# A change to a kernel

A Trainium2 kernel in Tile. Each change is traced through the code before it is run; then its result is given, and at the end why.

## The inputs

From the reference program:

~~~python
D_MODEL = 1024
BATCH = 1
SEQ = 512
DEPTH = 1
CTX_LEN = 256
GRID_W = 64
N_MOD = 6
ADA_SCALE = 0.5
LN_EPS = 1e-5
DN_ALPHA = (2 * DEPTH) ** 0.25
DN_BETA = (8 * DEPTH) ** -0.25
SSD_HEADS = 8
SSD_HEAD_DIM = 64
SSD_INNER = SSD_HEADS * SSD_HEAD_DIM
SSD_GROUPS = 2
SSD_STATE = 128
SSD_CONV = 3
SSD_CHUNK = 128
SSD_XBC = SSD_INNER + 2 * SSD_GROUPS * SSD_STATE
RWKV_HEADS = 4
RWKV_HEAD_DIM = 64
RWKV_WIDTH = RWKV_HEADS * RWKV_HEAD_DIM
RWKV_DECAY_LORA = 64
RWKV_ICLR_LORA = 64
RWKV_GATE_LORA = 128
RWKV_COLS = 3 * RWKV_WIDTH + 2 * RWKV_DECAY_LORA + 2 * RWKV_ICLR_LORA + RWKV_GATE_LORA
RWKV_LNX_EPS = 64e-5
GLA_HEADS = 4
GLA_KEY_DIM = 32
GLA_VAL_DIM = 64
GLA_K_WIDTH = GLA_HEADS * GLA_KEY_DIM
GLA_V_WIDTH = GLA_HEADS * GLA_VAL_DIM
GLA_GATE_LORA = 16
GLA_GATE_NORMALIZER = 16.0
GLA_CHUNK = 16
MIX_WIDTH = SSD_INNER + RWKV_WIDTH + GLA_V_WIDTH
N_EXPERTS = 64
TOP_K = 8
N_GROUPS = 8
TOPK_GROUPS = 4
EXPERT_DIM = 256
SHARED_DIM = 256
ROUTED_SCALE = 2.5
def setup_inputs(seed=0):
    out = dict(first_inputs(seed))
    for name, value in second_inputs(seed + 1).items():
        if name != "x":
            out[name + "_2"] = value
    return out
def setup_inputs(seed=0):
    import zlib
    import numpy as np
    out = dict(_drawn_inputs(seed))
    spreads = {}
    factors = {'ssd_conv_b': 3.512,
     'ssd_d': 3.195,
     'rwkv_w2': 3.695,
     'rwkv_a0': 6.4,
     'rwkv_kk': 2.67,
     'rwkv_lnx_w': 3.084,
     'rwkv_lnx_b': 4.662,
     'gla_norm_w': 2.88,
     'g_subln_2': 3.53,
     'g_ffn_2': 2.874,
     'g_final_2': 2.796}
    for name, (base, spread) in spreads.items():
        noise = np.random.default_rng([zlib.crc32(name.encode()), seed]).standard_normal(out[name].shape)
        drawn = base * np.exp(spread * noise) if base else spread * noise
        out[name] = jnp.asarray(drawn.astype(out[name].dtype))
    for name, factor in factors.items():
        out[name] = (out[name] * factor).astype(out[name].dtype)
    return out
~~~

## The kernel

This version passes the check below. Parts that the changes do not touch are left out, as marked.

~~~python
import math
from collections import deque
from contextlib import ExitStack
import numpy as np
import concourse.bacc as bacc
import concourse.bass as bass
import concourse.tile as tile
from concourse import mybir
from concourse._compat import with_exitstack
from concourse.bass_utils import run_bass_kernel_spmd
F32 = mybir.dt.float32
F32R = mybir.dt.float32r
# ... lines 13 to 16 left out
OP = mybir.AluOpType
# ... lines 18 to 20 left out
P = 128
D = 1024
KT = D // P
T = 512
TC = 256
TA = T + TC
NT = T // P
NTA = TA // P
NCH = TA // 64
BACK = (3, 2, 1, 0)
NX, NS, NP = 4, 8, 26
# ... lines 32 to 66 left out
RMS_EPS = 1e-6
NEG = -1e30
PICKED = -2e30
def bc(ap, n):
    return ap.unsqueeze(len(ap.shape)).to_broadcast(list(ap.shape) + [n])
CH = 64 * 64 + 64
class Kernel:
    def __init__(self, ctx, tc, I, out, dbg=None):
        self.ctx, self.tc, self.nc, self.I, self.out = ctx, tc, tc.nc, I, out
        self.dbg = dbg
        self.nacc = 4
    def dump(self, name, ap):
        if self.dbg is not None:
            self.dbg(self.nc, name, ap)
    def pool(self, name, bufs=1, space=None, ctx=None, side=None):
        kw = {"space": space} if space is not None else {}
        if side is not None:
            kw["side"] = side
        if space != DRAM:
            kw["reuse_waits"] = "tile"
        return (ctx or self.ctx).enter_context(self.tc.tile_pool(name=name, bufs=bufs, **kw))
    def acc(self, name):
        return self.ps.tile([P, 512], F32, tag="acc", name=name, bufs=self.nacc)
    def sm(self, name):
        return self.ps.tile([P, 512], F32, tag="sm", name=name, bufs=4)
    def split(self, h, l, src):
        nc = self.nc
        nc.scalar.copy(h, src)
        nc.vector.tensor_tensor(l, src, h.bitcast(F32), OP.subtract)
    def mm3(self, out, ah, al, bh, bl, start, stop):
        mm = self.nc.tensor.matmul
        mm(out, ah, bh, start=start, stop=False)
        mm(out, ah, bl, start=False, stop=False)
        mm(out, al, bh, start=False, stop=stop)
    def rstd(self, out, var, scale, eps):
        nc = self.nc
        p, n = var.shape[0], var.free_size()
        nc.vector.tensor_scalar(out, var, scale, eps, OP.mult, OP.add)
        nc.gpsimd.tensor_tensor(out, out, self.mhalf[:p, :n], OP.pow)
# ... lines 106 to 147 left out
        def rest(pool):
            nc.sync.dma_start(c, self.I["mconsts"])
            nc.sync.dma_start(self.prow, self.I["prow"].to_broadcast([P, NPR]))
            lf = pool.tile([P, 2 * 2 * 64], F32, name="levf", bufs=1)
            nc.sync.dma_start(lf, self.I["levels"])
            nc.gpsimd.tensor_copy(self.lev.rearrange("p a b c -> p (a b c)"), lf)
# ... lines 154 to 160 left out
        pm = self.sm(f"adap{i}")[:4, :256]
        for k0 in range(0, KT, 4):
            h, l = [w.tile([P, 4, 256], F32R, tag=x, name=f"ada{x}{i}{k0}", bufs=2) for x in "hl"]
# ... lines 164 to 172 left out
        dst = (self.sh1 if i < 4 else self.sc1)[:, :, i % 4 * 2:i % 4 * 2 + 2]
# ... lines 174 to 177 left out
        V = nc.vector
        which, cols = i // 4, slice(i % 4 * 256, i % 4 * 256 + 256)
        src = slice((8 + i) * 256, (9 + i) * 256)
# ... lines 181 to 184 left out
        acc = self.ada.tile([P, 256], F32, tag="acc", name=f"adas{i}", bufs=2)
# ... lines 186 to 191 left out
        def end():
            pm = self.sm(f"adap{i}")[:1, :256]
            nc.tensor.matmul(pm, self.ones[:, :1], acc, start=True, stop=True)
            if which == 2:
                V.scalar_tensor_tensor(m, m, 1.0, pm, OP.add, OP.add)
            else:
                V.tensor_tensor(m, m, pm, OP.add)
            nc.sync.dma_start(self.mods[which:which + 1, cols], m)
        return end
    def make_u(self, rest, prep, each):
        nc, I = self.nc, self.I
        V, G = nc.vector, nc.gpsimd
        up = self.up
        self.uh = up.tile([P, KT, TA], F32R, name="uh")
        self.ul = up.tile([P, KT, TA], F32R, name="ul")
# ... lines 207 to 217 left out
                def load(t):
                    src = I["ctx"][0, t * P:(t + 1) * P, :] if t < 2 else I["x"][0, (t - 2) * P:(t - 1) * P, :]
                    nc.sync.dma_start(lns[t], src)
# ... lines 221 to 231 left out
                        uf = lp.tile([P, 512], F32, tag="uf", name=f"uf{k}_{t0}")[:, :w]
# ... lines 233 to 254 left out
        h = self.wp.tile([P, KT, 272], F32R, tag="wh", name=name + "h")[:, :, :n]
        l = self.wp.tile([P, KT, 272], F32R, tag="wl", name=name + "l")[:, :, :n]
# ... lines 257 to 275 left out
        pm = self.acc(name)[:, :n] if out is None else out
# ... lines 277 to 281 left out
        nc, I = self.nc, self.I
# ... lines 283 to 298 left out
        first = []
# ... lines 300 to 432 left out
        V = nc.vector
        nm = [P, NTA, 16]
        tile_ = lambda n: self.ms.tile(nm, F32, name=n)
        dt, la, acs, tot, eacs, dend, etot = self.sd = [tile_(n) for n in ("dt", "la", "acs", "tot", "eacs", "dend", "etot")]
        tmp = dend
        V.scalar_tensor_tensor(tmp, self.dtt, -1.0, self.dtt, OP.mult, OP.max)
        nc.scalar.activation(tmp, tmp, AF.Exp, scale=-1.0)
        nc.scalar.activation(tmp, tmp, AF.Ln, bias=1.0)
# ... lines 441 to 460 left out
        V, G = nc.vector, nc.gpsimd
# ... lines 462 to 464 left out
        s2 = self.pool("ssd2", bufs=2, ctx=cx)
# ... lines 466 to 523 left out
            y = s2.tile([P, 8, 64], F32, tag="ys", name=f"ys{t}", bufs=1)
# ... lines 525 to 539 left out
    def rms_groups(self, pool, dst, y, group, w, tag, gate=None):
# ... lines 541 to 546 left out
        ss = pool.tile([P, g], F32, tag=tag + "s", name=tag + "s")
# ... lines 548 to 555 left out
    def gla_prep(self, d):
        nc = self.nc
        V, G = nc.vector, nc.gpsimd
# ... lines 559 to 582 left out
        if d == 1:
            E = gt("gE")
# ... lines 585 to 613 left out
        V = nc.vector
# ... lines 615 to 629 left out
        V, G = nc.vector, nc.gpsimd
# ... lines 631 to 695 left out
        nc, I = self.nc, self.I
        V, G = nc.vector, nc.gpsimd
# ... lines 698 to 711 left out
            V.tensor_scalar(self.bh, pc[:, PC["w0"]:PC["w0"] + 8], 0.5, None, OP.mult)
# ... lines 713 to 729 left out
            def first(d, n):
                ready[d, n] = self.rwkv_first(d, ORDER[d][n], n)
# ... lines 732 to 741 left out
        V = nc.vector
# ... lines 743 to 772 left out
        V, G = nc.vector, nc.gpsimd
        nb = self.r2.tile([P, 16, 16], F32, tag="nb", name=f"nb{n}", bufs=1)
        vt = self.r2.tile([P, 16, 16], F32, tag="vt", name=f"vt{n}", bufs=1)
        tmp = self.r2.tile([P, 16, 16], F32, tag="nt", name=f"nt{n}", bufs=1)
# ... lines 777 to 789 left out
    def rwkv_prep(self, d, t):
        nc = self.nc
        V, G = nc.vector, nc.gpsimd
# ... lines 793 to 795 left out
        N = 2 * P
        ts_ = slice(t * P, t * P + N)
# ... lines 798 to 813 left out
        L, E = one("L"), one("E")
# ... lines 815 to 838 left out
        PR = r2.tile([P, 2, 2, N], F32, tag=f"PR{d}", name=f"PR{d}{t}")
# ... lines 840 to 855 left out
    def rwkv_step(self, d, t, n, ready):
        nc = self.nc
        V, G = nc.vector, nc.gpsimd
# ... lines 859 to 861 left out
        ps = lambda name: self.rps(d, f"{name}{d}{t}")
        isx = t >= 2
        half = [slice(0, 64), slice(64, 128)]
# ... lines 865 to 869 left out
        def each(out, lhsT, rhs, at=range(8)):
# ... lines 871 to 873 left out
        of = lambda ap: (lambda c, s: ap[c, s])
# ... lines 875 to 878 left out
        for a0, a1 in ((0, 2), (2, 3)):
            pk = [ps(f"tk{a0}{h}")[:, :(a1 - a0) * 256].rearrange("p (a s k) -> p a s k", a=a1 - a0, s=4) for h in range(2)]
            for a_ in range(a0, a1):
                for i in range(2):
                    for m in range(2):
                        for c in half:
                            at = slice(i * P + c.start, i * P + c.stop)
                            for h in range(2):
                                src = qd[half[h], a_, m, at] if a_ < 2 else PR[half[h], m, 0, at]
# ... lines 888 to 959 left out
    def rwkv_chain(self, d, t, S, MG, dC, Yt):
        nc = self.nc
        V = nc.vector
        mm = nc.tensor.matmul
        half = [slice(0, 64), slice(64, 128)]
        ps = lambda name: self.rps(d, f"{name}{d}{t}")
# ... lines 966 to 990 left out
        V, G = nc.vector, nc.gpsimd
# ... lines 992 to 1020 left out
    def transpose_split(self, h, l, srcs):
# ... lines 1022 to 1025 left out
        for k0 in range(0, KT, per):
            pt = self.sm("tsp")
# ... lines 1028 to 1032 left out
    def rowvec(self, pool, name, ap):
        t = pool.tile([P, ap.shape[-1]], F32, name=name)
        self.nc.sync.dma_start(t, ap.to_broadcast([P, ap.shape[-1]]))
        return t
    def normalize(self, pool, dst, src, w, b, tag):
        V = self.nc.vector
# ... lines 1039 to 1041 left out
    def grans(self, pool, raws, parts, new=True):
# ... lines 1043 to 1046 left out
    def granule(self, kind, dt, n, name):
        q = self.free[kind]
        q.append(q.popleft())
        pool, tag = q[-1]
        return pool.tile([P, 2048], dt, tag=tag, name=name + kind, bufs=1)[:, :n]
    def load(self, src, name):
        raw = self.granule("r", F32, src.shape[-1], name)
        self.loaded = self.nc.sync.dma_start(raw, src).ins
        return raw, name
    def parts(self, loaded):
        raw, name = loaded
        h, l = [self.granule(k, F32R, raw.shape[-1], name) for k in "hl"]
        self.split(h, l, raw)
        return h, l
    def gran(self, src, name):
        return self.parts(self.load(src, name))
    def mix_out(self, cx, shared, begin):
        nc, I = self.nc, self.I
        V, G = nc.vector, nc.gpsimd
        hp = self.hp = self.pool("hp", ctx=cx)
# ... lines 1067 to 1072 left out
        def load(g):
            w[g] = self.load(I["w_out1_pack"][:, g * 2048:(g + 1) * 2048], f"wo{g}")
        def parts(g):
            w[g] = self.parts(w[g])
# ... lines 1077 to 1080 left out
            g1b = rp.tile([P, D], F32, tag="gate", name="g1b")
# ... lines 1082 to 1089 left out
        def out(t, g):
            gs = slice(g * 256, g * 256 + 256)
            pm = self.acc(f"wo{g}{t}")[:, :256]
            for k in range(KT):
                c = slice(k * 256, k * 256 + 256)
                self.mm3(pm, yT[t][0][:, k], yT[t][1][:, k], w[g][0][:, c], w[g][1][:, c], k == 0, k == KT - 1)
            tm = r2.tile([P, 256], F32, tag="mt", name=f"mt{g}{t}")
            V.tensor_tensor(tm, pm, tensors["g1b"][:, gs], OP.mult)
            V.scalar_tensor_tensor(self.x[:, t, gs], self.x[:, t, gs], ALPHA, tm, OP.mult, OP.add)
        hs = [None] * NT
        def norm(t):
# ... lines 1101 to 1109 left out
        def gate():
            self.g2b = rp.tile([P, D], F32, tag="gate", name="g2b1")
# ... lines 1112 to 1117 left out
    def route(self, t, r2, rb, rh, rl):
        V = self.nc.vector
        E = 64
        pm = self.sm(f"rt{t}")[:, :E]
# ... lines 1122 to 1159 left out
        rest = r2.tile([P, NX], F32, tag="wr", name=f"wr{t}")
        self.weight_parts(lambda i: self.tok[:, t, :, i], wts[:, :NX], rest)
    def weight_parts(self, part, wts, rest):
        V = self.nc.vector
# ... lines 1164 to 1168 left out
    def select(self, pool, dst, wt, places, toks, name):
        nc = self.nc
        n = wt.shape[-1]
        ps = self.sm(name)[:, :4 * n].rearrange("p (e a) -> p e a", e=n)
# ... lines 1173 to 1194 left out
    def down(self, name, g2, ep, hid, put, py=(), first=True, last=True):
        nc = self.nc
        h2, l2 = [g.rearrange("p (k n) -> p k n", k=2) for g in g2]
        pt = self.sm(name + "ht")[:, :256].rearrange("p (k t) -> p k t", k=2)
        for k in range(2):
            nc.tensor.transpose(pt[:, k], hid[:, k * P:(k + 1) * P], self.ident)
        th = ep.tile([P, 2, P], F32R, tag="th", name=name + "th")
        tl = ep.tile([P, 2, P], F32R, tag="tl", name=name + "tl")
        self.split(th, tl, pt)
        py = list(py)
        for half in range(2):
            if first:
                py.append(self.acc(name + f"y{half}"))
            hs = slice(half * 512, half * 512 + 512)
            for k in range(2):
                self.mm3(py[half], th[:, k], tl[:, k], h2[:, k, hs], l2[:, k, hs], first and k == 0, last and k == 1)
            if last:
                put(half, py[half])
        return py
    def moe(self):
        nc, I = self.nc, self.I
        V, G = nc.vector, nc.gpsimd
        E = 64
        self.hrows = self.dram.tile([T, D], F32, name="hrows")
        self.yrows = [self.dram.tile([T, D], F32, name=f"yrows{i}") for i in range(2)]
        cx = self.mcx = ExitStack()
# ... lines 1221 to 1232 left out
        with ExitStack() as c2:
# ... lines 1234 to 1243 left out
            sums, idx, ahead = [], {}, []
            static = lambda e: (lambda t: self.place[:, t, e:e + 1], lambda t: self.tok[:, t, e:e + 1])
            rank = lambda c: (lambda t: self.places[:, t, c:c + 1], lambda t: self.toks[:, t, c:c + 1])
            second = (lambda t: self.place2[:, t:t + 1], lambda t: self.toks[:, t, :1])
# ... lines 1248 to 1257 left out
            def begin():
                find(0)
                self.gather(xg[0], idx[0][0])
                find(1)
# ... lines 1262 to 1265 left out
            def putter(name, end):
                yo = []
                def put(half, py):
                    if half == 0:
                        yo.append(es.tile([P, D], F32, tag="yo", name="yo" + name))
                    hs = slice(half * 512, half * 512 + 512)
# ... lines 1272 to 1275 left out
            src = lambda w: [w[:, i * 2048:(i + 1) * 2048] for i in range(3)]
            with ExitStack() as c3:
                sh = []
# ... lines 1279 to 1282 left out
                def shared(t):
                    rows = slice(t * P, (t + 1) * P)
                    nc.sync.dma_start(self.yrows[1][rows, :], self.x[:, t])
                    def end(y):
                        nc.sync.dma_start(self.yrows[0][rows, :], y)
# ... lines 1288 to 1295 left out
            xg.append(ep.tile([P, D], F32, name="xg1", bufs=1))
# ... lines 1297 to 1337 left out
    def ordered(self, sp):
        E = 64
# ... lines 1340 to 1353 left out
    def order(self, pool):
        nc = self.nc
        V = nc.vector
        E = 64
        ps = self.sm("cnt")
# ... lines 1359 to 1377 left out
        po = self.sm("ord").rearrange("p (w t e) -> p w t e", w=2, t=NT)
        for w, src in enumerate((self.place, self.wts)):
            pt = self.sm(f"ot{w}")
# ... lines 1381 to 1405 left out
        rest = pool.tile([P, NT, E], F32, name="wrest")
# ... lines 1407 to 1415 left out
    def combine(self, loaded, done):
        nc = self.nc
        V, G = nc.vector, nc.gpsimd
        with self.mcx as cx:
# ... lines 1420 to 1422 left out
            ys = [m2.tile([P, D], F32, tag="y0", name=f"y0{t}") for t in range(NT)]
            for t in range(NT):
                nc.sync.dma_start(ys[t], self.yrows[0][t * P:(t + 1) * P, :])
            loaded()
            lw, lb = self.ln2
            for t in range(NT):
                x = self.x[:, t]
                V.tensor_tensor(x, x, ys[t], OP.add)
                if t < 2:
                    self.normalize(m2, x, x, lw, lb, "l2")
                else:
                    mu, rs = self.ln_stats(m2, x, LN_EPS, "l2")
                    V.scalar_tensor_tensor(x, x, mu, lw, OP.subtract, OP.mult)
                    nc.scalar.activation(x, x, AF.Copy, scale=rs)
                    G.tensor_tensor(x, x, lb, OP.add)
                done(t)
    def overflow(self, sp):
        nc, I = self.nc, self.I
        V, G = nc.vector, nc.gpsimd
        E = 64
# ... lines 1443 to 1445 left out
        with self.tc.For_i(0, n):
            with ExitStack() as cx:
# ... lines 1448 to 1455 left out
                V.tensor_tensor(oc[:, 1:2], ic, oc[:, 1:2], OP.subtract)
                V.tensor_scalar(one, self.iota[:, :E], oc[:, 0:1], None, OP.is_equal)
                for i, row in ((2, self.idf), (3, self.first)):
# ... lines 1459 to 1465 left out
                gr = [self.gran(w[:, i * 2048:(i + 1) * 2048], f"ovg{i}") for i in range(3)]
# ... lines 1467 to 1469 left out
                V.tensor_tensor(pr[:, :, 0], self.places, one.unsqueeze(1).to_broadcast([P, NT, E]), OP.mult)
                V.tensor_reduce(pj, pr[:, :, 0], AX.X, OP.add)
                V.tensor_tensor(pj, pj, oc[:, 3:4].to_broadcast([P, NT]), OP.subtract)
                pk = op.tile([P, NT, 3], F32, name="opk")
                for t in range(NT):
                    V.tensor_tensor(pr[:, t], self.toks[:, t, :, 1:].rearrange("p e a -> p a e"), one.unsqueeze(1).to_broadcast([P, 3, E]), OP.mult)
# ... lines 1476 to 1482 left out
                x = op.tile([P, D], F32, name="oxg")
                G.memset(x, 0.0)
                self.gather(x, idx)
                xh = op.tile([P, KT, P], F32R, name="oxh")
                xl = op.tile([P, KT, P], F32R, name="oxl")
                self.transpose_split(xh, xl, [x])
                yo = op.tile([P, D], F32, name="oyo")
                def put(half, py):
                    hs = slice(half * 512, half * 512 + 512)
                    V.tensor_tensor(yo[:, hs], py, self.g2b[:, hs], OP.mult)
                self.down("ov", gr[2], op, self.hidden("ov", gr, op, xh, xl, wt), put)
                self.scatter(0, yo, idx)
    def gather(self, x, idx):
        self.nc.gpsimd.indirect_dma_start(out=x, out_offset=None, in_=self.hrows, in_offset=bass.IndirectOffsetOnAxis(ap=idx, axis=0),
                                          bounds_check=T - 1, oob_is_err=False)
    def scatter(self, i, y, idx):
        self.nc.gpsimd.indirect_dma_start(out=self.yrows[i], out_offset=bass.IndirectOffsetOnAxis(ap=idx, axis=0), in_=y, in_offset=None,
                                          bounds_check=T - 1, oob_is_err=False, compute_op=OP.add)
    def norm_T(self, pool, gcol, name, jt, pt_):
        nc = self.nc
        V = nc.vector
        h = pool.tile([P, KT, T], F32R, tag="uh", name=name + "h")
# ... lines 1505 to 1528 stand in the diff
        t = self.w2.tile([P, 288], F32, tag="rtmp", name="rtmp")[:, :n]
        row = lambda ap, w: ap.rearrange("p (h d) -> p h d", d=w)
        V.tensor_tensor(row(t, 2 * half), row(src, 2 * half), sn.unsqueeze(1).to_broadcast([P, heads, 2 * half]), OP.mult)
        V.tensor_tensor(row(dst, half), row(src, half), cs.unsqueeze(1).to_broadcast([P, 2 * heads, half]), OP.mult)
        t4, d4 = [ap.rearrange("p (h a d) -> p h a d", h=heads, a=2) for ap in (t, dst)]
        for a in range(2):
            G.tensor_tensor(d4[:, :, a], d4[:, :, a], t4[:, :, 1 - a], OP.add)
    def idx_load(self, l):
        return [self.load(self.I["w_in_pack"][l, :, k * 1184:(k + 1) * 1184], f"wi{l}x{k}") for k in range(2)]
    def block2(self, start):
        nc, I = self.nc, self.I
        with ExitStack() as cx:
            self.ps = self.pool("psb", space=PSUM, ctx=cx)
            self.grans(self.pool("gp2", ctx=cx), 2, 2)
            self.u = self.pool("u2", ctx=cx)
            self.n2 = self.pool("n2", bufs=2, ctx=cx)
            cols = self.u.tile([P, 32], F32, name="cols2")
            norm = lambda l: self.norm_T(self.u, cols[:, l * 16:l * 16 + 8], f"nm{l}", ("po", 1), ("acc", 3))
            nm = norm(0)
            def loaded():
                nc.sync.dma_start(cols, I["pcol2"])
                self.wx = self.idx_load(0)
            start(loaded, nm[2])
            for l in range(2):
# ... lines 1553 to 1567 stand in the diff
    def mixer2(self, l, cx, uh, ul):
        nc, I = self.nc, self.I
        V, G = nc.vector, nc.gpsimd
        at = self.pool(f"at{l}", ctx=cx)
        self.w2 = self.pool(f"w2{l}", bufs=2, ctx=cx)
        w2 = self.w2
        new_set = lambda name: at.tile([P, 12, T], F32R, tag="set", bufs=2, name=name)
        iqT = new_set("iqT")
        ikT = iqT[:, 8]
        iw = at.tile([P, NT, 8], F32, name="iw")
        xs = [self.dram.tile([P, D], F32, name=f"xs{l}{t}") for t in range(NT)]
        for t in range(NT):
            nc.sync.dma_start(xs[t], self.x[:, t])
        mix = self.x
        far = at.tile([P, 64], BF16, name="far")
        V.tensor_scalar(far, self.farrow, self.lowcol, None, OP.mult)
        rp = at.tile([P, 576], F32, name="rope")
        nc.sync.dma_start(rp, I["rope"])
        cs = rp[:, 0:128].rearrange("p (t d) -> p t d", t=NT)
        sn = rp[:, 128:384].rearrange("p (t d) -> p t d", t=NT)
        csi = rp[:, 384:448].rearrange("p (t d) -> p t d", t=NT)
        sni = rp[:, 448:576].rearrange("p (t d) -> p t d", t=NT)
        lam_init = 0.8 - 0.6 * math.exp(-0.3 * l)
        lv = w2.tile([P, NT, P], F32, tag="pTs", name="lv")[:, :, :64]
        for j, nm in enumerate(("lam_q1_2", "lam_k1_2", "lam_q2_2", "lam_k2_2")):
            nc.sync.dma_start(lv[:, j], I[nm][l:l + 1].to_broadcast([P, 64]))
# ... lines 1594 to 1598 left out
        V.tensor_tensor(nlam, lm[:, 1:2], lm[:, 0:1], OP.subtract)
        V.tensor_scalar(nlam, nlam, lam_init, None, OP.subtract)
        gs = at.tile([P, P], F32, name="gs")
        nc.sync.dma_start(gs, I["g_subln_2"][l:l + 1].to_broadcast([P, P]))
        V.tensor_scalar(gs, gs, 1.0 - lam_init, None, OP.mult)
        late = []
        def catch_up(n=0):
            while len(late) > n:
                late.pop(0)()
        def indexer():
            w = [self.parts(r) for r in (self.wx if l == 0 else self.idx_load(l))]
            for t in range(NT):
                ts_ = slice(t * P, (t + 1) * P)
                pm = self.acc(f"pi{t}")[:, :296]
                for k in range(KT):
                    c = slice(k % 4 * 296, k % 4 * 296 + 296)
                    self.mm3(pm, uh[:, k, ts_], ul[:, k, ts_], w[k // 4][0][:, c], w[k // 4][1][:, c], k == 0, k == KT - 1)
                r = w2.tile([P, 288], F32, tag="rq", name=f"ri{t}", bufs=3)
                self.rope(r, pm[:, :288], csi[:, t], sni[:, t], 9, 16)
                nc.scalar.activation(iw[:, t], pm[:, 288:296], AF.Copy, scale=1 / 16.0)
                st = w2.tile([P, 9, 4, 32], F32R, tag="rs", name=f"rs{t}", bufs=1)
                r3 = r.rearrange("p (h d) -> p h d", h=9)
                nc.scalar.copy(st[:, :, 0], r3)
                V.tensor_tensor(st[:, :8, 1], r3[:, :8], st[:, :8, 0].bitcast(F32), OP.subtract)
                G.tensor_copy(st[:, :8, 2:], st[:, :8, :2])
                G.tensor_copy(st[:, 8, 1], st[:, 8, 0])
                V.tensor_tensor(st[:, 8, 2], r3[:, 8], st[:, 8, 0].bitcast(F32), OP.subtract)
                G.tensor_copy(st[:, 8, 3], st[:, 8, 2])
                def turn(t=t, st=st, ts_=ts_):
                    for j0, n in ((0, 4), (4, 4), (8, 1)):
                        pt = self.pst("pt", 2, "iT").bitcast(F32R)[:, :n * P].rearrange("p (m q) -> p m q", m=n)
                        for m in range(n):
                            nc.tensor.transpose(pt[:, m], st[:, j0 + m].rearrange("p a d -> p (a d)"), self.identr)
                        if n == 4:
                            nc.scalar.copy(iqT[:, j0:j0 + 4, ts_], pt)
                        else:
                            nc.scalar.copy(ikT[:, ts_], pt[:, 0])
                catch_up()
                late.append(turn)
        sets, vals, ws, ms = {}, {}, {}, []
        def weights(what, half):
            o = 2368 + ("qa", "ka", "va", "qb", "kb", "vb").index(what) * 4096 + half * 2048
            ws[what, half] = self.gran(I["w_in_pack"][l, :, o:o + 2048], f"wi{l}{what}{half}")
        def project(what, half, t0):
            wh, wl = ws[what, half]
            key = what[1] + str(half)
# ... lines 1645 to 1648 left out
            for t in (t0, t0 + 1):
                ts_ = slice(t * P, (t + 1) * P)
                pm = self.acc(f"pj{what}{t}")[:, :256]
                for k in range(KT):
                    c = slice(k * 256, k * 256 + 256)
                    self.mm3(pm, uh[:, k, ts_], ul[:, k, ts_], wh[:, c], wl[:, c], k == 0, k == KT - 1)
# ... lines 1655 to 1661 left out
                if what[0] == "q":
                    st = w2.tile([P, 512], F32R, tag="stq", name=f"st{what}{t}", bufs=2)
                    s4 = st.rearrange("p (j u d) -> p j u d", j=4, u=2)
# ... lines 1665 to 1674 left out
                def turn(srcs=srcs, ts_=ts_):
                    for part in (srcs[:4], srcs[4:]):
                        if part:
                            n = len(part)
                            pt = self.pst("pt", 2, "hT").bitcast(F32R)[:, :n * P].rearrange("p (m q) -> p m q", m=n)
# ... lines 1680 to 1687 left out
        def score(b):
# ... lines 1689 to 1691 left out
            for j in range(8):
                pd = self.pst("lg", 2, f"ix{b}{j}")[:, :n]
# ... lines 1694 to 1697 left out
                    r = w2.tile([P, T], F32, tag="lg", name=f"rl{b}{j}", bufs=4)[:, :n]
# ... lines 1699 to 1711 left out
        def logits(kind, i, b, j, mask=None):
# ... lines 1713 to 1717 left out
            pl = self.acc(name) if ms and j % 2 else self.pst("lg", 2, name)
# ... lines 1719 to 1725 left out
            lg = w2.tile([P, T], F32, tag="lg", name=name + "e", bufs=4)[:, :n]
            mxv = w2.tile([P, 1], F32, tag="mxv", name=name + "m", bufs=4)
            V.tensor_reduce(mxv, pl, AX.X, OP.min)
            return pl, lg, mxv
        def pv(out, p, v, c0, w, b):
            n = b + 1
            pt = self.pst("pt", 2, "pT")[:, :n * P].rearrange("p (s q) -> p s q", s=n)
            for s in range(n):
                nc.tensor.transpose(pt[:, s], p[:, s * P:(s + 1) * P], self.ident)
            st = w2.tile([P, NT, P], F32, tag="pTs", name="pTs")[:, :n]
            nc.scalar.copy(st, pt)
            for s in range(n):
                nc.tensor.matmul(out, st[:, s], v[:, s, c0:c0 + w], start=(s == 0), stop=(s == n - 1))
        po = self.pst("po", 1, f"po{l}").rearrange("p (a n) -> p a n", a=2)
        unit = [0]
        def out():
            unit[0] += 1
            return po[:, unit[0] % 2]
        def attend(b, i):
            o = out().rearrange("p (h d) -> p h d", h=4)
            rA = w2.tile([P, 4], F32, tag="rA", name=f"rA{b}{i}")
            for j in range(4):
                pl, lg, mxv = logits("a", i, b, j, Mb[b])
                nc.scalar.activation(lg, pl, AF.Exp, bias=mxv, scale=-1.0, accum_out=rA[:, j:j + 1])
                pv(o[:, j], lg, vals[f"a{i}"], j * 64, 64, b)
            V.reciprocal(rA, rA)
            V.tensor_tensor(mix[:, b, i * 256:i * 256 + 256].rearrange("p (h d) -> p h d", h=4), o, bc(rA, 64), OP.mult)
        def differ(b, i):
            o = out().rearrange("p (h d) -> p h d", h=2)
            rB = w2.tile([P, 2, 2], F32, tag="rB", name=f"rB{b}{i}")
            for h in range(2):
                ps_ = []
                for c in range(2):
                    pl, lg, mxv = logits("b", i, b, 2 * h + c)
                    nc.scalar.activation(lg, pl, AF.Exp, bias=mxv, scale=-1.0, accum_out=rB[:, c, h:h + 1])
                    ps_.append(lg)
# ... lines 1762 to 1766 left out
            ss = w2.tile([P, 2], F32, tag="obs", name=f"obs{b}{i}")
            V.scalar_tensor_tensor(rB[:, 0], rB[:, 0], RMS_EPS, rB[:, 0], OP.mult, OP.mult)
            m = mix[:, b, 512 + i * 256:512 + i * 256 + 256].rearrange("p (h d) -> p h d", h=2)
            nc.scalar.activation(m, o, AF.Square)
            V.tensor_reduce(ss, m, AX.X, OP.add)
            V.scalar_tensor_tensor(ss, ss, 1.0 / P, rB[:, 0], OP.mult, OP.add)
            G.tensor_tensor(ss, ss, self.mhalf[:, :2], OP.pow)
            V.tensor_tensor(m, o, bc(ss, P), OP.mult)
            G.tensor_tensor(m, m, gs.unsqueeze(1).to_broadcast([P, 2, P]), OP.mult)
        def mixed():
            ms.extend(self.u.tile([P, KT, T], F32R, tag=f"u{p}", name=f"m{p}{l}") for p in "hl")
        def finish(b):
            mh, ml = ms
            bs = slice(b * P, (b + 1) * P)
            for k0 in (4, 0):
                pt = self.pst("pt", 2, "mT").rearrange("p (k t) -> p k t", k=4)
                for k in range(4):
                    nc.tensor.transpose(pt[:, k], mix[:, b, (k0 + k) * P:(k0 + k + 1) * P], self.ident)
                self.split(mh[:, k0:k0 + 4, bs], ml[:, k0:k0 + 4, bs], pt)
            nc.sync.dma_start(self.x[:, b], xs[b])
        do = {"i": indexer, "c": catch_up, "s": score, "r": rounds, "w": weights, "p": project, "d": differ, "a": attend, "m": mixed,
              "f": finish}
# ... lines 1789 to 1801 stand in the diff
                self.mm3(pm, mh[:, k, ts_], ml[:, k, ts_], w[g][0][:, c], w[g][1][:, c], k == 0, k == KT - 1)
# ... lines 1803 to 1854 stand in the diff
        ss = pool.tile([P, 1], F32, tag=tag + "ss", name=tag + "ss")
# ... lines 1856 to 1869 stand in the diff
        rest = self.mixer_consts(c1)
        self.mx = self.pool("mx", ctx=c1)
        with ExitStack() as cs:
            with ExitStack() as cx:
                self.up = self.pool("u", ctx=cx)
                self.project(cx, cs, c1, rest)
            with ExitStack() as cx:
                self.gp = self.pool("glap", ctx=cx)
                do = {"k": self.keys, **self.ssd(cx), **self.gla(cx)}
                for f, *a in LINEAR:
                    do[f](*a)
        self.rwkv()
    def run(self):
        nc = self.nc
        self.consts()
        self.ymix = self.x
        self.dram = self.pool("dram", space=DRAM)
        with ExitStack() as c0:
            self.ps = self.pool("ps", space=PSUM, ctx=c0)
            with ExitStack() as c1:
                self.mixer(c1)
# ... lines 1891 to 1894 left out
W_IN = [([(o, n) for o, n in c], sum(n for _, n in c)) for c in
        ([(R + 256, 256)], [(R + 768, 256)], [(R + 512, 256)], [(R, 256)], [(R + 1024, 256)], [(512, 256)], [(768, 256)],
         [(1024, 256)], [(1280, 256)], [(2960, 256), (1536, 16)], [(2832, 128), (3216, 32)], [(0, 256)], [(256, 256)], [(3248, 256)])]
PCOLS = [("c", 8), ("c_ctx", 8), ("ada_b", 16), ("conv_w", 24), ("conv_b", 8), ("mu", 36), ("w0", 4), ("a0", 4), ("kk", 2),
# ... lines 1899 to 1908 left out
PR, NPR = _offsets(PROWS)
CONSTS = [("ident", P), ("ones", P), ("mhalf", 32), ("lowcol", 1), ("farrow", 64), ("triu", P), ("iota", P), ("iota1", P), ("iotap", 1),
          ("tokf", NT), ("endf", P + 8), ("pairs", 2)]
OCONSTS = [("keyrow", 64), ("keycol", 1), ("ranks", 64), ("idrow", P), ("first", 64)]
MCONSTS = [("tril", P), ("blk1", P), ("mask_f", P), ("mask_b", P), ("cm_f", P), ("cm_b", P), ("reset", TA), ("eye16", 256)]
CONST_COLS = sum(n for _, n in CONSTS)
MCONST_COLS = sum(n for _, n in MCONSTS)
OCONST_COLS = sum(n for _, n in OCONSTS)
def const_arrays():
    i = np.arange(P)
    r, q = i[:, None], i[None, :]
    same = r // 64 == q // 64
# ... lines 1921 to 1924 left out
    v = {"pairs": (r < 4) & (r % 2 == q[:, :2]), "keyrow": full(key[None, :64], 64), "keycol": key[:, None], "ranks": full(ranks[None, :], 64), "idrow": full(r, P),
         "first": full(np.where(e == 0, 256.0, 128.0)[None, :], 64),
         "ident": r == q, "ones": full(1.0, P), "mhalf": full(-0.5, 32), "lowcol": r < 64, "farrow": full(-NEG, 64),
         "iota": full(q, P), "iota1": full(q + 1, P), "iotap": r,
         "tokf": full(P * np.arange(NT)[None, :] - T, NT), "endf": full(np.array([[1.0] * P + [T] + [0] * 7]), P + 8), "triu": r <= q, "tril": r >= q, "blk1": same,
# ... lines 1930 to 1933 left out
    return [np.concatenate([np.asarray(v[k], np.float32) for k, _ in g], axis=1) for g in (CONSTS, MCONSTS, OCONSTS)]
def level_array():
# ... lines 1936 to 1938 left out
    for n in (16, 32):
        m = (r // (2 * n) == q // (2 * n)) & (r // n % 2 == 1) & (q // n % 2 == 0)
        out += [np.tile(m, (2, 1)), np.tile(m.T, (2, 1))]
    return np.concatenate(out, axis=1).astype(np.float32)
def col(v):
    v = np.asarray(v)
    return np.ascontiguousarray(v.reshape(-1, P).T)
def pack(inputs):
    g = {k: np.asarray(inputs[k]) for k in inputs}
    cols = {"c": col(g["c"]), "c_ctx": col(g["c_ctx"]), "ada_b": col(g["ada_b"][0, :2 * D]), "conv_w": col(g["ssd_conv_w"][0]), "conv_b": col(g["ssd_conv_b"][0]),
            "mu": col(g["rwkv_mu"][0]), "w0": col(g["rwkv_w0"][0]), "a0": col(g["rwkv_a0"][0]), "kk": col(g["rwkv_kk"][0]),
# ... lines 1950 to 1952 left out
    pcol = np.concatenate([cols[k] for k, _ in PCOLS], axis=1)
    prow = np.concatenate([rows[k].reshape(1, -1) for k, _ in PROWS], axis=1)
# ... lines 1955 to 1985 left out
def layout(d):
# ... lines 1987 to 1992 left out
    cols = lambda cs: np.concatenate([w[:, :, o:o + n] for o, n in cs], axis=2).reshape(P, -1)
# ... lines 1994 to 1997 left out
    a.update(levels=level_array(), rope=rope_array())
    return a
def kernel(**inputs):
    d = {k: np.asarray(v) for k, v in inputs.items()}
    nc = bacc.Bacc("TRN2", target_bir_lowering=False, num_devices=1)
    arrays, I = {}, {}
    for name, a in layout(d).items():
        arrays[f"in_{name}_dram"] = a
        I[name] = nc.dram_tensor(f"in_{name}_dram", a.shape, mybir.dt.from_np(a.dtype), kind="ExternalInput").ap()
# ... lines 2007 to 2011 left out
~~~

## The check

Each version is built for the chip and then run in the instruction-level simulator with its race detector on. The run must end, and the outputs must be finite and agree with the reference within bounds. A version can fail by a data race, a semaphore race, a deadlock, NaN or inf, wrong values, a read of memory that it has not written, or a refusal by the build. The simulator fills memory that was never written with NaN and refuses most reads of bytes that still belong to an earlier tile. Tile gives a tile its slot at its first write; tiles of one tag take their slots in the order in which the code first writes them, while other ready work may be reordered; a deadlock over slots is found when the kernel is built.

## Change 1, to the kernel above

~~~diff
--- before.py
+++ after.py
@@ -1505,24 +1505,60 @@
         l = pool.tile([P, KT, T], F32R, tag="ul", name=name + "l")
         def tile_(t):
             ts_ = slice(t * P, (t + 1) * P)
-            ss = self.n2.tile([P, 2], F32, tag="ss", name=f"{name}s{t}")
-            for k in range(2):
-                jk = self.pst(*jt, f"{name}j{t}{k}")
-                nc.scalar.activation(jk, self.x[:, t, k * 512:(k + 1) * 512], AF.Square, accum_out=ss[:, k:k + 1])
-            V.tensor_tensor(ss[:, :1], ss[:, :1], ss[:, 1:], OP.add)
-            self.rstd(ss[:, :1], ss[:, :1], 1.0 / D, RMS_EPS)
-            dg = self.n2.tile([P, P], F32, tag="dg", name=f"{name}d{t}")
-            V.tensor_scalar(dg, self.ident, ss[:, :1], None, OP.mult)
-            for k0 in range(0, KT, 4):
-                pt = self.pst(*pt_, f"{name}p{t}{k0}").rearrange("p (k t) -> p k t", k=4)
-                for k in range(4):
-                    nc.tensor.matmul(pt[:, k], self.x[:, t, (k0 + k) * P:(k0 + k + 1) * P], dg, start=True, stop=True)
+            for k0, pt in self.scaled_T(name, t, jt, pt_):
                 for k in range(4):
                     g = gcol[:, k0 + k:k0 + k + 1]
                     hv, lv = h[:, k0 + k, ts_], l[:, k0 + k, ts_]
                     nc.scalar.activation(hv, pt[:, k], AF.Copy, scale=g)
                     V.scalar_tensor_tensor(lv, pt[:, k], g, hv.bitcast(F32), OP.mult, OP.subtract)
         return h, l, tile_
+    def scaled_T(self, name, t, jt, pt_):
+        nc = self.nc
+        V = nc.vector
+        ss = self.n2.tile([P, 2], F32, tag="ss", name=f"{name}s{t}")
+        for k in range(2):
+            jk = self.pst(*jt, f"{name}j{t}{k}")
+            nc.scalar.activation(jk, self.x[:, t, k * 512:(k + 1) * 512], AF.Square, accum_out=ss[:, k:k + 1])
+        V.tensor_tensor(ss[:, :1], ss[:, :1], ss[:, 1:], OP.add)
+        self.rstd(ss[:, :1], ss[:, :1], 1.0 / D, RMS_EPS)
+        dg = self.n2.tile([P, P], F32, tag="dg", name=f"{name}d{t}")
+        V.tensor_scalar(dg, self.ident, ss[:, :1], None, OP.mult)
+        for k0 in range(0, KT, 4):
+            pt = self.pst(*pt_, f"{name}p{t}{k0}").rearrange("p (k t) -> p k t", k=4)
+            for k in range(4):
+                nc.tensor.matmul(pt[:, k], self.x[:, t, (k0 + k) * P:(k0 + k + 1) * P], dg, start=True, stop=True)
+            yield k0, pt
+    def norm_7(self, pool, tmp, gcol, name, jt, pt_):
+        nc = self.nc
+        V, G = nc.vector, nc.gpsimd
+        own = [pool.tile([P, 3, 4, 256], F32R, name=f"{name}y{p}") for p in "hl"]
+        sums = [self.u.tile([P, 4, 4, 256], F32R, tag=f"u{p}", name=f"{name}t{p}") for p in "hl"]
+        y = tmp.tile([P, KT, T], F32, tag="hh", name=name + "y")
+        def parts(dst, src, of, cols):
+            h, l = [d[:, of, :, cols] for d in dst]
+            nc.scalar.copy(h, src)
+            V.tensor_tensor(l, src, h.bitcast(F32), OP.subtract)
+        def tile_(t):
+            ts_ = slice(t * P, (t + 1) * P)
+            cols = slice(t % 2 * P, t % 2 * P + P)
+            for k0, pt in self.scaled_T(name, t, jt, pt_):
+                V.tensor_tensor(y[:, k0:k0 + 4, ts_], pt, bc(gcol[:, k0:k0 + 4], P), OP.mult)
+            quad = lambda k, t: y[:, 4 * k:4 * k + 4, t * P:(t + 1) * P]
+            if t >= 2:
+                for k in range(2):
+                    parts(own, quad(k, t), k, cols)
+                return
+            y11, y21, y12, y22 = quad(0, t + 2), quad(1, t + 2), quad(0, t), quad(1, t)
+            parts(own, y22, 2, cols)
+            ts = self.sw.tile([P, 4, 4, P], F32, tag="raw", name=f"{name}ts{t}")
+            V.tensor_tensor(ts[:, 0], y12, y11, OP.subtract)
+            V.tensor_tensor(ts[:, 1], y22, ts[:, 0], OP.subtract)
+            V.tensor_tensor(ts[:, 2], y22, y12, OP.subtract)
+            V.tensor_tensor(ts[:, 3], y21, ts[:, 1], OP.subtract)
+            for i in (1, 0, 2, 3):
+                parts(sums, ts[:, i], i, cols)
+        forms = [(d[0][:, i], d[1][:, i]) for d, n in ((own, 3), (sums, 4)) for i in range(n)]
+        return dict(zip(("y11", "y21", "y22", "t1", "t2", "t3", "t4"), forms)), tile_
     def rope(self, dst, src, cs, sn, heads, half):
         V, G = self.nc.vector, self.nc.gpsimd
         n = heads * 2 * half
@@ -1553,15 +1589,13 @@
                 with ExitStack() as c2:
                     mh, ml = self.mixer2(l, c2, *nm[:2])
                 with ExitStack() as c2:
-                    up = self.pool(f"uf{l}", ctx=c2)
-                    nf = self.norm_T(up, cols[:, l * 16 + 8:l * 16 + 16], f"nf{l}", ("lg", 2), ("pt", 2))
-                    self.out2(l, mh, ml, nf[2])
-                    self.dump(f"xm{l}", self.x)
-                    if l == 0:
+                    def then():
+                        nonlocal nm
+                        if l:
+                            return self.final()
                         nm = norm(1)
-                        self.ffn(l, c2, *nf[:2], nm[2])
-                    else:
-                        self.ffn(l, c2, *nf[:2], self.final(c2))
+                        return nm[2]
+                    self.ffn(l, c2, lambda first, done: self.out2(l, mh, ml, first, done), cols[:, l * 16 + 8:l * 16 + 16], then)
                 self.dump(f"xf{l}", self.x)
     def pst(self, tag, bufs, name):
         return self.ps.tile([P, 512], F32, tag=tag, name=name, bufs=bufs)
@@ -1789,13 +1823,15 @@
         for f, *a in STEPS:
             do[f](*a)
         return ms
-    def out2(self, l, mh, ml, done):
+    def out2(self, l, mh, ml, first, done):
         w = [None] * 4
         for g, t in [(g, t) for g in (0, 1) for t in BACK] + [(g, t) for t in BACK for g in (2, 3)]:
             gs_ = slice(g * 256, g * 256 + 256)
             ts_ = slice(t * P, (t + 1) * P)
             if t == BACK[0]:
                 w[g] = self.gran(self.I["w_out_pack"][l, :, g * 2048:(g + 1) * 2048], f"wo{l}{g}")
+                if g == 3:
+                    first()
             pm = self.acc(f"wo{t}")[:, :256]
             for k in range(KT):
                 c = slice(k * 256, k * 256 + 256)
@@ -1803,52 +1839,119 @@
             self.nc.vector.tensor_tensor(self.x[:, t, gs_], self.x[:, t, gs_], pm, OP.add)
             if g == 3:
                 done(t)
-    def ffn(self, l, cx, uh, ul, done):
+    def ffn(self, l, cx, out, gcol, done):
         nc, I = self.nc, self.I
-        V = nc.vector
+        V, G = nc.vector, nc.gpsimd
         hp = self.pool(f"hid{l}", ctx=cx)
-        h2 = self.pool(f"hid2{l}", bufs=2, ctx=cx)
-        NF = 11
-        for grp in range(2):
-            f0 = grp * NF
-            hh = hp.tile([P, NF, T], F32R, tag="hh", name=f"hh{grp}")
-            hl = hp.tile([P, NF, T], F32R, tag="hl", name=f"hl{grp}")
-            for f in range(0, NF, 2):
-                nf = min(2, NF - f)
-                sl = slice((f0 + f) * 1024, (f0 + f + nf) * 1024)
-                wg = self.gran(I["w_gate_pack"][l, :, sl], f"wg{l}{grp}{f}")
-                wu = self.gran(I["w_up_pack"][l, :, sl], f"wu{l}{grp}{f}")
-                for j in range(nf):
-                    ps = []
-                    for nm, (wh, wl) in (("g", wg), ("u", wu)):
-                        pm = self.acc(f"ff{nm}")
-                        for hs in (slice(256, 512), slice(0, 256)) if grp + f == 0 else (slice(0, T),):
-                            for k in range(KT):
-                                c = slice((j * 8 + k) * P, (j * 8 + k + 1) * P)
-                                self.mm3(pm[:, hs], wh[:, c], wl[:, c], uh[:, k, hs], ul[:, k, hs], k == 0, k == KT - 1)
-                        ps.append(pm)
-                    hd = h2.tile([P, T], F32, tag="hd", name=f"hd{f}{j}")
-                    nc.scalar.activation(hd, ps[0], AF.Silu)
-                    V.tensor_tensor(hd, hd, ps[1], OP.mult)
-                    self.split(hh[:, f + j], hl[:, f + j], hd)
+        sw = self.sw = self.pool(f"sw{l}", ctx=cx)
+        h2 = self.h2 = self.pool(f"hid2{l}", bufs=2, ctx=cx)
+        ys, norm = self.norm_7(self.pool(f"uf{l}", ctx=cx), hp, gcol, f"nf{l}", ("lg", 2), ("pt", 2))
+        done = done()
+        GROUPS = ((0, 8), (8, 8), (16, 6))
+        units = [(f, w) for f0, n in GROUPS for f in range(f0, f0 + n, 2) for w in ("gate", "up")]
+        state = {}
+        def weights(n):
+            f, w = units[n]
+            raw, name = self.load(I[f"w_{w}_pack"][l, :, f * 1024:(f + 2) * 1024], f"w{w[0]}{l}{f}")
+            x = raw.rearrange("p (i n) -> p i n", i=4)
+            sr = sw.tile([P, 4, 512], F32, tag="raw", name=name + "s")
+            G.tensor_tensor(sr[:, 1], x[:, 2], x[:, 3], OP.add)
+            G.tensor_tensor(sr[:, 0], sr[:, 1], x[:, 0], OP.subtract)
+            G.tensor_tensor(sr[:, 2], x[:, 0], x[:, 2], OP.subtract)
+            G.tensor_tensor(sr[:, 3], x[:, 1], sr[:, 0], OP.subtract)
+            if n == 0:
+                xs = hp.tile([P, 2, 2048], F32R, tag="hl", name="x0")
+                h, l_ = xs[:, 0], xs[:, 1]
+            else:
+                h, l_ = [self.granule(k, F32R, 2048, name) for k in "hl"]
+            a, b = slice(0, 1024), slice(1536, 2048)
+            self.split(h[:, a], l_[:, a], raw[:, a])
+            p = {"x11": (h, l_, 0), "x12": (h, l_, 512), "x22": (h, l_, 1536)}
+            for i, names in enumerate((("s2", "s1"), ("s3", "s4"))):
+                sh, sl = [sw.tile([P, 1024], F32R, tag=f"s{k}", bufs=3, name=f"{name}s{k}{i}") for k in "hl"]
+                nc.scalar.copy(sh, sr[:, 2 * i:2 * i + 2])
+                (G if i else V).tensor_tensor(sl, sr[:, 2 * i:2 * i + 2], sh.bitcast(F32), OP.subtract)
+                for j, nm in enumerate(names):
+                    p[nm] = (sh, sl, j * 512)
+                if i == 0:
+                    self.split(h[:, b], l_[:, b], raw[:, b])
+            return p
+        def product(n, x, y, bank):
+            wh, wl, o = state[n]["w"][x]
+            yh, yl = ys[y]
+            for k in range(4):
+                c = slice(o + k * P, o + k * P + P)
+                self.mm3(bank, wh[:, c], wl[:, c], yh[:, k], yl[:, k], k == 0, k == 3)
+        def first(n):
+            if n >= len(units) or n in state:
+                return
+            s = state[n] = {"w": w0 if n == 0 else weights(n)}
+            s["a"] = self.acc(f"fa{n}").rearrange("p (i t) -> p i t", i=2)
+            product(n, "x11", "y11", s["a"][:, 0])
+            s["p1"] = h2.tile([P, 256], F32, tag="p1", name=f"p1{n}", bufs=3)
+            nc.scalar.copy(s["p1"], s["a"][:, 0])
+        def second(n):
+            if n >= len(units) or "b" in state[n]:
+                return
+            s = state[n]
+            s["b"] = self.pst("lg", 2, f"fb{n}").rearrange("p (i t) -> p i t", i=2)
+            product(n, "x12", "y21", s["b"][:, 1])
+        def rest(n, hh, hl, i):
+            s = state[n]
+            a, b, p1 = s["a"], s["b"], s["p1"]
+            c = self.pst("pt", 2, f"fc{n}").rearrange("p (i t) -> p i t", i=2)
+            d = self.pst("po", 1, f"fd{n}")[:, :256]
+            r = s["r"] = h2.tile([P, 4, 256], F32, tag="rg" if n % 2 == 0 else "ru", bufs=2 if n % 2 == 0 else 1, name=f"r{n}")
+            u3 = h2.tile([P, 256], F32, tag="u3", name=f"u3{n}")
+            product(n, "s2", "t2", b[:, 0])
+            V.tensor_tensor(r[:, :2], b, p1.unsqueeze(1).to_broadcast([P, 2, 256]), OP.add)
+            product(n, "s1", "t1", c[:, 0])
+            product(n, "s3", "t3", a[:, 1])
+            V.tensor_tensor(u3, r[:, 0], a[:, 1], OP.add)
+            product(n, "x22", "t4", c[:, 1])
+            V.tensor_tensor(r[:, 2:], c, u3.unsqueeze(1).to_broadcast([P, 2, 256]), OP.add)
+            V.tensor_tensor(r[:, 0], r[:, 0], c[:, 0], OP.add)
+            product(n, "s4", "y22", d)
+            V.tensor_tensor(r[:, 0], r[:, 0], d, OP.add)
+            if n % 2 == 0:
+                nc.scalar.activation(r, r, AF.Silu)
+            else:
+                g = state[n - 1]["r"]
+                V.tensor_tensor(g, g, r, OP.mult)
+                self.split(hh[:, i:i + 2], hl[:, i:i + 2], g)
+        w0 = {}
+        out(lambda: w0.update(weights(0)), norm)
+        for n in range(3):
+            first(n)
+            if n < 2:
+                second(n)
+        n = 0
+        for grp, (f0, nf) in enumerate(GROUPS):
+            hh, hl = [hp.tile([P, 8, T], F32R, tag=f"h{p}", name=f"h{p}{grp}") for p in "hl"]
+            for f in range(0, nf, 2):
+                for _ in range(2):
+                    first(n)
+                    second(n)
+                    rest(n, hh, hl, f)
+                    n += 1
+            last = grp == len(GROUPS) - 1
             for half in range(2):
                 hs_ = slice(half * 512, half * 512 + 512)
                 pd = [self.pst(tag, bufs, f"dn{t}") for t, (tag, bufs) in enumerate((("lg", 2), ("lg", 2), ("pt", 2), ("pt", 2)))]
-                def down(t, f, n, w):
+                def down(t, f, m, w):
                     ts_ = slice(t * P, (t + 1) * P)
-                    for j in range(n):
+                    for j in range(m):
                         c = slice(j * 512, j * 512 + 512)
-                        self.mm3(pd[t], hh[:, f + j, ts_], hl[:, f + j, ts_], w[0][:, c], w[1][:, c], f + j == 0, f + j == NF - 1)
+                        self.mm3(pd[t], hh[:, f + j, ts_], hl[:, f + j, ts_], w[0][:, c], w[1][:, c], f + j == 0, f + j == nf - 1)
                 o = (half * 22 + f0) * 512
-                w = [(f, n, self.gran(I["w_down_pack"][l, :, o + f * 512:o + (f + n) * 512], f"wd{l}{grp}{half}{f}"))
-                     for f, n in ((0, 4), (4, 4), (8, 3))]
+                w = [(f, m, self.gran(I["w_down_pack"][l, :, o + f * 512:o + (f + m) * 512], f"wd{l}{grp}{half}{f}"))
+                     for f, m in ((0, 4), (4, nf - 4))]
                 for t in range(NT):
                     down(t, *w[0])
                 for t in range(NT):
-                    for i in (1, 2):
-                        down(t, *w[i])
+                    down(t, *w[1])
                     V.tensor_tensor(self.x[:, t, hs_], self.x[:, t, hs_], pd[t], OP.add)
-                    if grp + half == 2:
+                    if last and half:
                         done(t)
     def rms_rows(self, pool, dst, src, g, tag):
         nc = self.nc
@@ -1856,14 +1959,15 @@
         nc.scalar.activation(dst, src, AF.Square, accum_out=ss)
         self.rstd(ss, ss, 1.0 / D, RMS_EPS)
         nc.vector.scalar_tensor_tensor(dst, src, ss, g, OP.mult, OP.mult)
-    def final(self, cx):
+    def final(self):
         nc, I = self.nc, self.I
-        p1 = self.pool("fin", ctx=cx)
-        p2 = self.pool("fin2", bufs=2, ctx=cx)
-        g = self.rowvec(p1, "gfin", I["g_final_2"].rearrange("(o n) -> o n", o=1))
+        g = []
         def tile_(t):
-            y = p2.tile([P, D], F32, tag="y", name=f"fy{t}")
-            self.rms_rows(p2, y, self.x[:, t], g, "fr")
+            if not g:
+                g.append(self.h2.tile([P, D], F32, tag="ru", bufs=1, name="gfin"))
+                nc.sync.dma_start(g[0], I["g_final_2"].rearrange("(o n) -> o n", o=1).to_broadcast([P, D]))
+            y = self.h2.tile([P, D], F32, tag="rg", name=f"fy{t}")
+            self.rms_rows(self.n2, y, self.x[:, t], g[0], "fr")
             nc.sync.dma_start(self.out[0, t * P:(t + 1) * P, :], y)
         return tile_
     def mixer(self, c1):
~~~

### Trace

1. The hunks, in order.
 - `norm_T` hands its statistics and transposing matmuls to a generator, `scaled_T`. Tags are the same: `ss` and `dg` in `n2`, and PSUM tags `jt` and `pt_`.
 - New `norm_7`: `own` (pool `uf`), `sums` (pool `u`, tags `uh`/`ul`), `y` (pool `hid`, tag `hh`), `ts` (pool `sw`, tag `raw`).
 - `block2`: `ffn` now calls `out2` itself. `then` makes `norm(1)` or `final`.
 - `out2`: calls `first()` once, at g=3, t=3.
 - `ffn`: seven products per pair of feature tiles, groups of 8, 8 and 6. PSUM tags `acc`, `lg`, `pt`, `po`; SBUF tags `raw`, `sh`, `sl`, `p1`, `rg`, `ru`, `u3`, `hh`, `hl`.
 - `final`: `gfin` in `ru`, `y` in `rg`.

2. Is the seven-product algebra right? The old index `(j * 8 + k) * P` makes quarter 0 of `raw` f0,k0-3 (A11), then A12, A21, A22.
 - `sr[1]`=A21+A22=S1; `sr[0]`=S1-A11=S2; `sr[2]`=A11-A21=S3; `sr[3]`=A12-S2=S4. The names `("s2","s1")`, `("s3","s4")` at offsets 0 and 512 agree.
 - `y11 = quad(0, t + 2)`: column block 1 is tokens 256-511 and block 2 is tokens 0-255. `ts`: T1=B12-B11, T2=B22-T1, T3=B22-B12, and `ts[3]`=B21-T2, which is minus the usual T4.
 - In `rest`, `r[:, :2]` = (P6, P2)+P1 = (U2, C11). `u3`=U2+P7. `r[:, 2:]`=(P5, -P4)+U3=(C22, C21). `r[:, 0]`=U2+P5+P3=C12.
 - The order C12, C11, C22, C21 is f0 tokens 0-255, f0 tokens 256-511, then f1 likewise: natural order for `hh[:, i:i+2]`. The values are right.

3. Is every part of `ys` written before use? Order is `BACK` = 3,2,1,0. t=3 writes `own[:, 0]` and `own[:, 1]` at columns 128-255, and t=2 writes 0-127. t=1 reads `y` of tile 3 and its own, and writes `own[:, 2]` and all four `sums` at 128-255; t=0 writes 0-127. Each [P,4,256] form is complete. Of the weights, h columns 1024-1535 (A21) are never written; `p` holds only x11, x12 and x22, so nothing reads them. With nf=6, `hh` planes 6-7 stay unwritten and `down` stops at f+j=5.

4. PSUM groups. `a[:, 0]` takes P1 and later `a[:, 1]` takes P7 with `start` at k=0. The Trainium skill's PSUM page says the first matmul clears bits of the whole bank but not data. Does that damage P1? P1 has finished and gets no further addition, and `p1` is copied out before. `b[:, 1]` (P2) ends before `b[:, 0]` (P6) starts, and `c[:, 0]` before `c[:, 1]`. No two groups are open in a bank at once. Tile orders the matmuls against the ScalarE and VectorE reads of the bank. Tags come to lg 2 + pt 2 + po 1 + acc 3 = 8 banks, with the acc count as `("acc", 3)` gives it; the line setting `nacc` is left out.

5. Do `sums` clobber `mh`/`ml`? Both use `self.u` tags `uh`/`ul`, one slot each, 16 KiB. `sums` is first written in `tile_(1)`, called before the matmuls of t=0 that still read `mh`. The release of `mh` depends on all its readers, so no overwrite. Is it a cycle? The t=0 matmuls need `w[2]`, `w[3]`, `mh` and an `acc` slot freed by the VectorE add into `self.x`; none needs `sums`, `ts` or `raw`. Ready work may pass the waiting copy, so `mh` frees, `sums` is written, `ts1` leaves `raw`, and `ts0` follows. Closed without a cycle.

6. `sh`/`sl` have 3 slots and each unit takes 2. Unit 0 takes slots 0 and 1, unit 1's first takes slot 2, and its second waits for unit 0's `s2`/`s1`, read in `rest(0)`. Program order puts `weights(2)` before `rest(0)`. Does `rest(0)` need anything behind the wait? It uses `fa0`, `fb0`, `fc0`, `fd0`, `r0` and `u3`; the stalled items are unit 1's second pair, then `sr2` (one `raw` slot) and unit 2's pair. `first(2)` needs x11 only, split from `raw` alone. So `rest(0)` proceeds and frees the slot.

7. Granules, 2 raw and 2 each of h, l. Unit 0 puts its parts in `x0` (tag `hl`), so its parts need not wait for the h and l granules that `w[2]`/`w[3]` hold. Units 1 and 2 take the two granules after `out2`. Unit 3 reuses unit 1's, and `first(3)` is called after `rest(2)`. A middle trip, n=8, comes after the downs of group 0. The last is n=21. `hl0` is first written in `rest(1)`, after `x0`'s last reader, `x22` in `rest(0)`. `hh0` follows the last reads of `y`. `lg`: `fb0`, `fb1`, then `fb2` after `rest(1)`.

8. Operand legality. GpSimd touches only `raw`, `sr`, `sh`, `sl`, all SBUF. Each VectorE add has one PSUM input (`b`, `a[:, 1]`, `c`, `d`). The moving size is 256. Two calls pair shapes of equal count but different grouping: `nc.scalar.copy(sh, sr[:, 2 * i:2 * i + 2])` ([P,1024] against [P,2,512]) and `self.split(hh[:, i:i + 2], ..., g)` ([P,2,512] against [P,4,256]). Both sides are dense, so the element streams match; whether the builder asks for equal shapes the Trainium skill does not say. This stays a residual doubt.

9. Space, bytes per partition. `uf` 24576; `hid` 32768; `sw` 8192+24576; `hid2` 3072+8192+4096+2048=17408; sum 107520. Beside it: x 16384, u 32896, granules 49152, n2 about 1100, constants 880 columns 3520, `identr` 512 if it is a [P,P] tile. Total about 211100, against about 208 KiB (the SBUF page). It fits by under 2 KiB on the visible lines. Further resident tiles stand in left-out lines, so the total cannot be closed exactly.

10. `final` and `then`. `gfin` waits for the last `ru` reader (`rest(21)`), and its bytes arrive before `rms_rows` through Tile's dependency. `y` in `rg` is 4096 bytes, two slots. `nonlocal nm` binds block2's variable, so `mixer2(1)` gets the new tiles. `nm1` shares `uh`/`ul` with `sums`, whose last reads are in `rest(21)`, before the last `down`. Old `grp + half == 2` becomes `last and half`, true once per t. Down offsets `(half * 22 + f0) * 512` cover 0-7, 8-15 and 16-21.

11. Weighing. No fault follows from the printed lines. The riskiest access is the write of `sums` into the slots of `mh`/`ml` while `out2` is unfinished; the t=0 matmuls in `self.mm3(pm, mh[:, k, ts_], ...)` depend on nothing behind that write, so the release comes. Remaining doubts are the tight SBUF total and the regrouped operand shapes, both build refusals. The forecast is a pass.

Verdict before the run: it passes the check (chance of passing: 73 in 100).

### Result

The version passed the check.

## Why change 1 passed

A near version deadlocked:

~~~text
DeadlockException: Deadlock detected!
Tile wu08sh1_20010 (needed by I-20012, InstTensorCopy from kernel.py::94) is waiting for a slot of tag 'sh' of pool 'sw0' (bufs=3); all of that tag's slots are held by wg08sh0_19883, wg08sh1_19889, wu08sh0_20004.
Tile wd0014r_20200 (needed by I-20201, InstDMACopy from kernel.py::1054) is waiting for a slot of tag 'gr0' of pool 'gp2' (bufs=1); all of that tag's slots are held by wd0004r_20084.
Tile wd0004h_20086 (needed by I-20088, InstTensorCopy from kernel.py::94) is waiting for a slot of tag 'gh0' of pool 'gp2' (bufs=1); all of that tag's slots are held by wu08h_20000.
[cut]
~~~

From that version to this one (the hunks that bear on the fault; 6 others are left out):

~~~diff
--- before.py
+++ after.py
@@ -1871,55 +1877,53 @@
                     self.split(h[:, b], l_[:, b], raw[:, b])
             return p
-        def product(n, x, y, bank, start=True):
+        def product(n, x, y, bank):
             wh, wl, o = state[n]["w"][x]
             yh, yl = ys[y]
             for k in range(4):
                 c = slice(o + k * P, o + k * P + P)
-                self.mm3(bank, wh[:, c], wl[:, c], yh[:, k], yl[:, k], start and k == 0, k == 3)
-        lo, hi = slice(0, 256), slice(256, 512)
-        def copy(n, tag):
-            c = h2.tile([P, 256], F32, tag=tag, name=f"{tag}{n}")
-            nc.scalar.copy(c, state[n]["A"])
-            state[n][tag] = c
-        def begin(n):
-            if n >= len(units):
+                self.mm3(bank, wh[:, c], wl[:, c], yh[:, k], yl[:, k], k == 0, k == 3)
+        def first(n):
+            if n >= len(units) or n in state:
                 return
-            s = state[n] = {"w": weights(n)}
-            s["A"] = self.acc(f"fa{n}")[:, :256]
-            s["B"] = self.pst("lg", 2, f"fb{n}")[:, :256]
-            s["r"] = h2.tile([P, 2, T], F32, tag="rg" if n % 2 == 0 else "ru", bufs=2 if n % 2 == 0 else 1, name=f"r{n}")
-            product(n, "x11", "y11", s["A"])
-            copy(n, "p1")
-            product(n, "x12", "y21", s["B"])
-            V.tensor_tensor(s["r"][:, 0, hi], s["p1"], s["B"], OP.add)
-        def middle(n):
+            s = state[n] = {"w": w0 if n == 0 else weights(n)}
+            s["a"] = self.acc(f"fa{n}").rearrange("p (i t) -> p i t", i=2)
+            product(n, "x11", "y11", s["a"][:, 0])
+            s["p1"] = h2.tile([P, 256], F32, tag="p1", name=f"p1{n}", bufs=3)
+            nc.scalar.copy(s["p1"], s["a"][:, 0])
+        def second(n):
+            if n >= len(units) or "b" in state[n]:
+                return
             s = state[n]
-            product(n, "s2", "t2", s["A"], False)
-            copy(n, "u2")
-            s["C"] = self.pst("pt", 2, f"fc{n}")[:, :256]
-            product(n, "s1", "t1", s["C"])
-            product(n, "s3", "t3", s["A"], False)
-            copy(n, "u3")
-            V.tensor_tensor(s["r"][:, 1, lo], s["u3"], s["C"], OP.add)
-        def end(n, hh, hl, i):
-            s = state.pop(n)
-            state[n] = s
-            product(n, "x22", "t4", s["A"], False)
-            product(n, "s4", "y22", s["C"], False)
-            r = s["r"]
-            V.tensor_tensor(r[:, 0, lo], s["u2"], s["C"], OP.add)
+            s["b"] = self.pst("lg", 2, f"fb{n}").rearrange("p (i t) -> p i t", i=2)
+            product(n, "x12", "y21", s["b"][:, 1])
+        def rest(n, hh, hl, i):
+            s = state[n]
+            a, b, p1 = s["a"], s["b"], s["p1"]
+            c = self.pst("pt", 2, f"fc{n}").rearrange("p (i t) -> p i t", i=2)
+            d = self.pst("po", 1, f"fd{n}")[:, :256]
+            r = s["r"] = h2.tile([P, 4, 256], F32, tag="rg" if n % 2 == 0 else "ru", bufs=2 if n % 2 == 0 else 1, name=f"r{n}")
+            u3 = h2.tile([P, 256], F32, tag="u3", name=f"u3{n}")
+            product(n, "s2", "t2", b[:, 0])
+            V.tensor_tensor(r[:, :2], b, p1.unsqueeze(1).to_broadcast([P, 2, 256]), OP.add)
+            product(n, "s1", "t1", c[:, 0])
+            product(n, "s3", "t3", a[:, 1])
+            V.tensor_tensor(u3, r[:, 0], a[:, 1], OP.add)
+            product(n, "x22", "t4", c[:, 1])
+            V.tensor_tensor(r[:, 2:], c, u3.unsqueeze(1).to_broadcast([P, 2, 256]), OP.add)
+            V.tensor_tensor(r[:, 0], r[:, 0], c[:, 0], OP.add)
+            product(n, "s4", "y22", d)
+            V.tensor_tensor(r[:, 0], r[:, 0], d, OP.add)
             if n % 2 == 0:
-                nc.scalar.activation(r[:, 1, hi], s["A"], AF.Silu)
-                nc.scalar.activation(r[:, 1, lo], r[:, 1, lo], AF.Silu)
-                nc.scalar.activation(r[:, 0], r[:, 0], AF.Silu)
+                nc.scalar.activation(r, r, AF.Silu)
             else:
-                g = state.pop(n - 1)["r"]
-                state.pop(n)
-                V.tensor_tensor(g[:, 1, hi], g[:, 1, hi], s["A"], OP.mult)
-                V.tensor_tensor(g[:, 1, lo], g[:, 1, lo], r[:, 1, lo], OP.mult)
-                V.tensor_tensor(g[:, 0], g[:, 0], r[:, 0], OP.mult)
+                g = state[n - 1]["r"]
+                V.tensor_tensor(g, g, r, OP.mult)
                 self.split(hh[:, i:i + 2], hl[:, i:i + 2], g)
+        w0 = {}
+        out(lambda: w0.update(weights(0)), norm)
         for n in range(3):
-            begin(n)
+            first(n)
+            if n < 2:
+                second(n)
         n = 0
         for grp, (f0, nf) in enumerate(GROUPS):
@@ -1927,10 +1931,7 @@
             for f in range(0, nf, 2):
                 for _ in range(2):
-                    middle(n)
-                    if n:
-                        begin(n + 2)
-                    end(n, hh, hl, f)
-                    if n == 0:
-                        pass
+                    first(n)
+                    second(n)
+                    rest(n, hh, hl, f)
                     n += 1
             last = grp == len(GROUPS) - 1
~~~

The easiest place to break was the boundary between feature groups, where the next group's weights compete with group 0's down weights for granules. The near version's `begin(n + 2)` loaded units 8 and 9 at n=6 and n=7, before group 0's down loop. Two units need four `sh` tiles and `bufs=3` gives three. The message shows it: `wu08sh1` waits while `wg08sh0`, `wg08sh1` and `wu08sh0` hold every slot. Unit 8's s products, in `middle(8)` and `end(8)`, come after the downs in the code. The downs stall too: `wd0004h` waits for `gh0`, held by `wu08h`, whose reader `x22` is in `end(9)`, also after the downs. `wd0014r` then waits for `gr0`, held by `wd0004r`, which is not yet split. The PSUM link is likely and lies in the cut part: `fc8` wants a `pt` slot, and the `pt` tiles of `dn2` and `dn3` are written first.

Here the loop runs `first(n)`, `second(n)`, `rest(n)`. Only the prologue looks ahead, to unit 2, so `weights(8)` follows group 0's downs and no next-group unit holds a granule that they still need. In the prologue, `rest(0)` needs nothing from unit 1's second pair. The deciding rule, that tiles of one tag are first written in code order, is the page's own account of Tile; the slot holders are from the message.

On a chip. No chip run of this version is shown, and a pass in the simulator leaves that open.

The trace in hindsight. The forecast rests on steps 5 to 7. Step 7 held the decisive fact, "A middle trip, n=8, comes after the downs of group 0", but did not say what it prevents; step 6 tested the `sh` slots in the prologue only.

Step 8 is false twice. "GpSimd touches only `raw`, `sr`, `sh`, `sl`": `rstd`, called in `scaled_T`, also runs `pow` on `ss` and `mhalf`, both SBUF. "Two calls pair shapes": a third does, the subtract writing `sl` ([P,1024]) from `sr[:, 2 * i:2 * i + 2]` ([P,2,512]).

The result settles the regrouped shapes as accepted and the space as sufficient. Step 9's total rested on left-out residents, and step 4's on a left-out change of `nacc`. Step 4's "the line setting `nacc` is left out" is not exact: `self.nacc = 4` is printed in `__init__`, and with that value the tags would come to nine banks.

To carry over. When a software-pipelined loop is regrouped, check at each group boundary whether units begun early hold slots that the work between the groups needs, counting tiles per unit against `bufs`.
